# A change to a kernel

A Trainium2 kernel in raw Bass. Each change is traced through the code before it is run; then its result is given, and at the end why.

## The inputs

From the reference program:

~~~python
D_MODEL = 2048
BATCH = 1
SEQ = 256
DEPTH = 1
D_MIX = D_MODEL
SB_HEAD_DIM = 64
SB_WIDTH = D_MIX // 4
SB_HEADS = SB_WIDTH // SB_HEAD_DIM
SSM_WIDTH = D_MIX // 4
SSM_GROUP_CH = 16
SSM_GROUPS = SSM_WIDTH // SSM_GROUP_CH
SSM_STATE = 64
DIFF_WIDTH = D_MIX - SB_WIDTH - SSM_WIDTH
DIFF_HEAD_DIM = 64
DIFF_V_DIM = 2 * DIFF_HEAD_DIM
DIFF_HEADS = DIFF_WIDTH // DIFF_V_DIM
IN_COLS = 3 * SB_WIDTH + SSM_WIDTH + 3 * DIFF_WIDTH
N_GROUPS = 4
EXPERTS_PER_GROUP = 8
N_EXPERTS = N_GROUPS * EXPERTS_PER_GROUP
TOP_K_IN_GROUP = 2
D_EXPERT = D_MODEL // 4
Q_BLOCK = 128
EPS = 1e-6
kernel_name = 'hybrid_sb_s5_diffattn_hmoe'
~~~

The reference program's inputs, by name, type and shape:

~~~text
x: float32 [1, 256, 2048]
norm_mix_g: float32 [1, 2048]
w_in: float32 [1, 2048, 5120]
sb_norm_g: float32 [1, 512]
ssm_lam_re: float32 [1, 32, 64]
ssm_lam_im: float32 [1, 32, 64]
ssm_b_re: float32 [1, 32, 64, 16]
ssm_b_im: float32 [1, 32, 64, 16]
ssm_c_re: float32 [1, 32, 16, 64]
ssm_c_im: float32 [1, 32, 16, 64]
ssm_d: float32 [1, 32, 16]
ssm_log_dt: float32 [1, 32]
ssm_w_glu: float32 [1, 512, 512]
ssm_b_glu: float32 [1, 512]
ssm_norm_g: float32 [1, 512]
diff_lq1: float32 [1, 64]
diff_lk1: float32 [1, 64]
diff_lq2: float32 [1, 64]
diff_lk2: float32 [1, 64]
diff_subln_g: float32 [1, 128]
w_out: float32 [1, 2048, 2048]
norm_ffn_g: float32 [1, 2048]
router_group_w: float32 [1, 2048, 4]
router_group_b: float32 [1, 4]
router_expert_w: float32 [1, 4, 2048, 8]
router_expert_b: float32 [1, 4, 8]
expert_w1: float32 [1, 32, 2048, 512]
expert_w3: float32 [1, 32, 2048, 512]
expert_w2: float32 [1, 32, 512, 2048]
final_norm_g: float32 [2048]
~~~

## The kernel

This version passes the check below. Parts that the changes do not touch are left out, as marked.

~~~python
import concourse.bass as bass
from concourse import mybir
from contextlib import ExitStack
import math
D = 2048
T = 256
P = 128
TB = T // P
DC = D // P
SBW = D // 4
SBH = SBW // 64
SSW = D // 4
# ... lines 13 to 16 left out
NG, EPG = 4, 8
NE = NG * EPG
DE = D // 4
EC = DE // P
# ... lines 21 to 27 left out
SLOT = 64
QE = P // SLOT
ITERS = NE // QE
PASSES = T // SLOT
EXTRA = 8
# ... lines 33 to 36 left out
OUT_UNITS = [[(8 * half + c, o) for c in range(8)] for o, half in ((0, 0), (1, 0))]
# ... lines 38 to 54 left out
def build(nc, x, norm_mix_g, w_in, sb_norm_g, lam_re, lam_im, b_re, b_im, c_re, c_im, ssm_d, log_dt,
          w_glu, b_glu, ssm_norm_g, lq1, lk1, lq2, lk2, subln_g, w_out, norm_ffn_g,
          rg_w, rg_b, re_w, re_b, e_w1, e_w3, e_w2, final_g, out):
    F = mybir.dt.float32
    BF = mybir.dt.bfloat16
# ... lines 60 to 65 left out
    with ctx:
        def sb(name, shape, dt=F):
            return ctx.enter_context(nc.sbuf_tensor(name, shape, dt))
        def sem(name):
            return ctx.enter_context(nc.semaphore(name))
        ring4_at = -(-nc.sbuf_base // 32) * 32
        ring4 = sb("ring4", [P, 4 * UW])
        reg_e = sb("reg_e", [P, 2 * UW])
# ... lines 74 to 79 stand in the diff
        act_lo = nc.alloc_sbuf_tensor_at("act_lo", [P, DC, T], R, offset=ring4_at + 4 * 2 * UW)
# ... lines 81 to 87 stand in the diff
            return (j + 4) % SLOTS_B
        def used(n_, k):
            return n_ * 6 + SLOTS_B + k
        def unit(s):
            return slot(s).rearrange("p (c n) -> p c n", n=512)
        def unit2(s):
            return slot(s).rearrange("p (c n) -> p c n", n=D)
        def v3(ap, b):
            return ap.rearrange("p (a b) -> p a b", b=b)
        xt = v3(reg_x[:, :], D)
        h_T = v3(reg_y[:, :], T)
        yT = v3(reg_y[:, :], T)
        xn = v3(reg_y[:, :], D)
# ... lines 101 to 103 left out
        s_ab = [reg_d[:, i * 1024:(i + 1) * 1024].rearrange("p (k r t) -> p k r t", k=2, t=T) for i in range(2)]
        s_v = [v3(reg_d[:, 2048 + i * 512:2560 + i * 512], T) for i in range(2)]
        s_w = v3(reg_d[:, 3072:3584], T)
        s_df = [reg_d[:, 3584 + i * 1024:4608 + i * 1024].rearrange("p (k r t) -> p k r t", k=2, t=T) for i in range(2)]
        s_s = [v3(reg_d[:, 5632 + i * 512:6144 + i * 512], T) for i in range(2)]
# ... lines 109 to 132 left out
        ident = sb("ident", [P, P])
        ones = sb("ones", [P, P])
        tri_neg = sb("tri_neg", [P, P])
        ones_neg = sb("ones_neg", [P, P])
        ident_b = sb("ident_b", [P, P], BF)
# ... lines 138 to 140 left out
        smask_b = sb("smask_b", [P, P], BF)
        stack2 = sb("stack2", [P, SLOT])
        rowm = sb("rowm", [P, 4])
        cmask = sb("cmask", [P, 2])
        iota_i = reg_s[:, 3072:3072 + SLOT].bitcast(I32)
        iota_s = sb("iota_s", [P, SLOT])
        prow = sb("prow", [DC, 4, P])
        pcol = sb("pcol", [P, 64])
        g_mix, g_ffn = pcol[:, 0:16], pcol[:, 16:32]
# ... lines 150 to 152 left out
        sw = sb("sw", [P, 24, ST])
        scol = sw[:, 19:24, :]
        pw = sb("pw", [P, 4, ST])
        dt2 = sb("dt2", [ST, 2])
        ki = sb("ki", [P, ST], I32)
        crT = sb("crT", [P, 2, ST, 32])
        lamv = sb("lamv", [P, 4, 64])
        lam_s = sb("lam_s", [P, 8])
        rmsc = sb("rmsc", [P, 16])
# ... lines 162 to 167 stand in the diff
            return (pj[b], pj[2 + b], at[2 + b], pj[b])[o]
        ring_in = [sem(f"ring_in{i}") for i in range(SLOTS_B)]
        row_hi = sem("row_hi")
        row_lo = sem("row_lo")
# ... lines 172 to 174 left out
        slot_free = sem("slot_free")
        x_in = [sem(f"x_in{i}") for i in range(2)]
        lam_in = sem("lam_in")
        par_in = sem("par_in")
        c_in = sem("c_in")
        lq_in = sem("lq_in")
# ... lines 181 to 186 stand in the diff
        b_zero = sem("b_zero")
        gchain = sem("gchain")
        vchain = sem("vchain")
        achain = sem("achain")
# ... lines 191 to 245 left out
        hn_s = sem("hn_s")
        h_hi = sem("h_hi")
# ... lines 248 to 255 left out
        rt_e = sem("rt_e")
        rk_done = sem("rk_done")
        rk_ready = sem("rk_ready")
        e_sel = sem("e_sel")
# ... lines 260 to 273 stand in the diff
        f_rs = sem("f_rs")
        f_out = sem("f_out")
        f_st = sem("f_st")
        block = ctx.enter_context(nc.Block())
        hi = reg_t[:, 0:2048].bitcast(BF).rearrange("p (b d) -> p b d", d=D)
        mid = reg_t[:, 2048:4096].bitcast(BF).rearrange("p (b d) -> p b d", d=D)
        lo = reg_s[:, 0:2048].bitcast(BF).rearrange("p (b d) -> p b d", d=D)
        lg = v3(reg_s[:, 2048:2048 + 2 * 36], 36)
        sel = v3(reg_s[:, 2128:2128 + 2 * NE], NE)
        selb = reg_s[:, 2256:2256 + NE].bitcast(BF).rearrange("p (b e) -> p b e", e=NE)
        x_cnt = reg_s[:, 2192:2192 + NE]
        x_q = v3(reg_s[:, 2288:2288 + 2 * NE], NE)
        rtmp = reg_s[:, 2352:2352 + 256]
        posx = v3(reg_s[:, 2608:2608 + 2 * (NE + EXTRA)], NE + EXTRA)
        gatx = v3(reg_s[:, 2688:2688 + 2 * (NE + EXTRA)], NE + EXTRA)
        pos, gat = posx[:, :, 0:NE], gatx[:, :, 0:NE]
        x_n = reg_s[:, 2768:2768 + NE]
        x_c = reg_s[:, 2800:2800 + NE]
        x_e = reg_s[:, 2832:2832 + NE]
# ... lines 293 to 295 left out
        x_in_e = v3(reg_s[:, 2900:2900 + EXTRA * NE], NE)
        x_t = reg_s[:, 3156:3156 + 2 * EXTRA * NE].rearrange("p (b x e) -> p b x e", b=2, e=NE)
# ... lines 298 to 300 left out
        r_goh, r_xg, r_ex, r_desc = r_(128, NG), r_(136, 5), r_(146, 5), rtmp[:, 156:164]
        r_big = rtmp[:, 164:228].rearrange("p (b k e) -> p b k e", b=2, e=EPG)
        xeT = v3(reg_y[:, 0:2048], P)
        a1 = reg_y[:, 2048:2560]
# ... lines 305 to 327 stand in the diff
            for b in range(TB):
                sp.dma_start(xt[:, b, :], x_v[:, b, :]).then_inc(x_in[b], 16)
            sp.dma_start(spar[:, 0, :], lam_re.rearrange("l (j h) n -> (l j) (h n)", h=2)).then_inc(lam_in, 16)
            sp.dma_start(spar[:, 1, :], lam_im.rearrange("l (j h) n -> (l j) (h n)", h=2)).then_inc(lam_in, 16)
            sp.dma_start(dt2[:, :], log_dt.rearrange("l (j h) -> (l j) h", h=2)).then_inc(lam_in, 16)
            sp.dma_start(prow[:, 0, :], norm_mix_g.rearrange("l (c p) -> (l c) p", p=P)).then_inc(par_in, 16)
            sp.dma_start(prow[:, 1, :], norm_ffn_g.rearrange("l (c p) -> (l c) p", p=P)).then_inc(par_in, 16)
            for i, r in enumerate((sb_norm_g, ssm_norm_g, b_glu)):
                sp.dma_start(prow[4 * i:4 * i + 4, 2, :], r.rearrange("l (c p) -> (l c) p", p=P)).then_inc(par_in, 16)
            sp.dma_start(prow[12:16, 2, :], ssm_d.rearrange("l (q g) c -> (l q) (g c)", q=4)).then_inc(par_in, 16)
            sp.dma_start(prow[0:1, 3, :], subln_g).then_inc(par_in, 16)
            def later_parameters():
                for k, (cn, c) in enumerate(((cnat, c_re), (cnat2, c_im))):
                    cv = c.rearrange("l (q g) c n -> (l g c) q n", q=4)
                    for d in range(2):
                        sp.dma_start(cn[:, :, d, :], cv).then_inc(c_in, 16)
                for i, r in enumerate((lq1, lk1, lq2, lk2)):
                    sp.dma_start(lamv[:, i, :], r.broadcast_to([P, 64])).then_inc(lq_in, 16)
                for k in range(NG):
# ... lines 347 to 352 stand in the diff
                s = n % SLOTS_A
                if n < 2 * NB:
                    c0 = BLOCKS[n // 2][2]
                    src = w_in_u[:, 8 * (n % 2):8 * (n % 2) + 8, c0:c0 + 512]
                else:
                    (c0, o), (c1, o1) = OUT_UNITS[n - 2 * NB][0], OUT_UNITS[n - 2 * NB][-1]
                    src = w_out_u[:, c0:c1 + 1, 512 * o:512 * o1 + 512]
                if n >= SLOTS_A:
                    sp.wait_ge(row_lo, 8 * (n - SLOTS_A + 1))
                sp.dma_start(slot(s).rearrange("p (c n) -> p c n", n=src.shape[-1]), src).then_inc(ring_in[s], 16)
                if n == 1:
                    later_parameters()
                if n == 12:
                    sp.wait_ge(bu_done, ST)
                    for b in range(TB):
                        sp.dma_start(xt[:, b, :], x_v[:, b, :]).then_inc(x2_in, 16)
            def item(n_, e):
                for k in range(6):
                    s = slot_of(k)
                    sp.wait_ge(slot_free, n_ * 6 + k + 1)
                    w = (w1_v, w3_v, w2_v)[k // 2]
                    src = w[:, ds(e, 1), k % 2, :, :]
                    sp.dma_start(unit(s) if k < 4 else unit2(s), src.rearrange("p e c n -> p (e c) n")).then_inc(ring_in[s], 16)
            with sp.Fori(0, NE) as e:
                item(e, e)
            sp.wait_ge(rk_ready, 2)
            extra = sp.value_load(n_extra[0:1, 0:1], min_val=0, max_val=EXTRA - 1)
# ... lines 380 to 382 left out
            for k in range(2 * TB):
                sp.wait_ge(f_out, k + 1)
                w = slice(D // 2 * (k % 2), D // 2 * (k % 2) + D // 2)
                sp.dma_start(out_v[:, k // 2, w], xt[:, k // 2, w]).then_inc(f_st, 16)
            sp.wait_ge(f_st, 16 * 2 * TB)
        @block.gpsimd
        def _(g):
# ... lines 390 to 428 left out
            def lows(done):
                while row[0] < min(done + BUFS, ROWS):
# ... lines 431 to 433 left out
                    G.tensor_tensor(w_lo[:, i % BUFS, :], unit(u % SLOTS_A)[:, c, :], w_hi[:, i % BUFS, :], ALU.subtract).then_inc(row_lo, 1)
# ... lines 435 to 448 left out
            def h_rest(u):
                g.wait_ge(h_hi, u + 1)
                G.tensor_tensor(piece(hr1, u), piece(hn, u), piece(hi, u), ALU.subtract).then_inc(h_r1, 1)
            def h_low(u):
                g.wait_ge(h_mid, u + 1)
                G.tensor_tensor(piece(lo, u), piece(hr1, u), piece(mid, u), ALU.subtract).then_inc(h_lo, 1)
# ... lines 455 to 459 left out
        def _(a):
            A = nc.scalar
            cp = ACT.Copy
            half = D // 2
            a.wait_ge(x_in[0], 16)
            A.activation(xn[:, 0, :], xt[:, 0, :], ACT.Square, accum_out=rmsc[:, 0:1]).then_inc(xsum, 1)
            a.wait_ge(x_in[1], 16)
            A.activation(xn[:, 1, 0:half], xt[:, 1, 0:half], ACT.Square, accum_out=rmsc[:, 14:15]).then_inc(xsum, 1)
            a.wait_ge(rstd_s, 1)
            A.activation(rmsc[:, 4:6], rmsc[:, 2:4], ACT.Sqrt).then_inc(achain, 1)
            a.wait_ge(rstd_s, 2)
            for i in range(2):
                w = slice(half * i, half * i + half)
                A.activation(xn[:, 0, w], xt[:, 0, w], cp, scale=rmsc[:, 6:7]).then_inc(xnorm, 1)
            row = [0]
            def highs(done):
                while row[0] < min(done + BUFS, ROWS):
# ... lines 477 to 482 left out
                    A.activation(w_hi[:, i % BUFS, :], unit(u % SLOTS_A)[:, c, :], cp).then_inc(row_hi, 1)
# ... lines 484 to 493 left out
            def evac(n_):
# ... lines 495 to 497 left out
                for k in range(2):
                    src = pj[2 * (n_ % 2) + k]
# ... lines 500 to 546 left out
            A.activation(rstd_t, at[2][:, 0:T], ACT.Sqrt, scale=1.0 / SSW, bias=lam_s[:, 6:7]).then_inc(nrt, 1)
            for hp in range(SBH // 2):
# ... lines 549 to 556 left out
                A.activation(sp_e[:, :, :], sp_a[:, :, :], ACT.Exp, scale=-1.0).then_inc(z_abs, 2)
# ... lines 558 to 568 left out
                A.activation(yT[:, hp, :], at[2][:, 0:T], cp).then_inc(sbo_evac, 1)
# ... lines 570 to 578 left out
            A.activation(rstd_t, at[3][:, 0:T], ACT.Sqrt, scale=1.0 / SBW, bias=lam_s[:, 6:7]).then_inc(nrt, 1)
# ... lines 580 to 593 left out
            def df_copy(h):
                a.wait_ge(d_pv, h + 1)
                A.activation(yT[:, 8 + h, :], at[3][:, (h % 2) * T:(h % 2) * T + T], cp).then_inc(d_y, 1)
# ... lines 597 to 605 left out
            def y_high(k):
# ... lines 607 to 609 left out
                A.activation(act_hi[:, 4 * k:4 * k + 4, :], yT[:, 4 * k:4 * k + 4, :], cp).then_inc(y_hi, 1)
# ... lines 611 to 636 left out
            def h_squares(k):
                a.wait_ge(h_add, TB * (k + 1))
# ... lines 639 to 642 left out
            def h_evac(n_):
                a.wait_ge(tr_done, DC // 2 + n_ + 1)
                for k in range(2):
                    c = 2 * n_ + k
                    last = A.activation(h_T[:, c, :], pj[2 + n_ % 2][:, k * T:(k + 1) * T], cp, scale=g_ffn[:, c:c + 1])
# ... lines 648 to 662 left out
            h_squares(3)
            h_evac(6)
            a.wait_ge(h_rs, 1)
            A.activation(rmsc[:, 4:6], rmsc[:, 2:4], ACT.Sqrt).then_inc(achain, 1)
# ... lines 667 to 674 stand in the diff
            for u in range(4):
                h_high(u)
            for u in range(4):
                h_middle(u)
            a.wait_ge(rt_m, 1)
# ... lines 680 to 699 stand in the diff
            extra = a.value_load(n_extra[0:1, 0:1], min_val=0, max_val=EXTRA - 1)
            with a.If(extra > 0):
                with a.Fori(0, extra) as x_:
# ... lines 703 to 709 stand in the diff
                a.wait_ge(f_rs, 2 * b + 1)
                A.activation(rmsc[:, 4 + b:5 + b], rmsc[:, 2 + b:3 + b], ACT.Sqrt).then_inc(f_sq, 1)
        @block.vector
        def _(v):
# ... lines 714 to 720 left out
            def exp_rows(dst, src, k, f, t, kint):
                link(V.tensor_scalar(dst, src, -87.0, 88.0, ALU.max, ALU.min))
                src = dst
                link(V.tensor_scalar(t, src, 1.0 / math.log(2.0), MAGIC, ALU.mult, ALU.add))
                link(V.tensor_scalar(k, t, MAGIC, -126.0, ALU.subtract, ALU.max))
                link(V.tensor_scalar(k, k, 127.0, None, ALU.min))
                link(V.scalar_tensor_tensor(f, k, -0.693359375, src, ALU.mult, ALU.add))
# ... lines 728 to 735 left out
            half = D // 2
            V.scalar_tensor_tensor(xn[:, 1, half:], xt[:, 1, half:], 1.0, xt[:, 1, half:], ALU.mult, ALU.mult,
                                   accum_out=rmsc[:, 15:16]).then_inc(xsum, 1)
            v.wait_ge(xsum, 3)
            link(V.tensor_tensor(rmsc[:, 1:2], rmsc[:, 14:15], rmsc[:, 15:16], ALU.add))
            V.tensor_scalar(rmsc[:, 2:4], rmsc[:, 0:2], 1.0 / D, EPS, ALU.mult, ALU.add).then_inc(rstd_s, 1)
            v.wait_ge(achain, 1)
            V.reciprocal(rmsc[:, 6:8], rmsc[:, 4:6]).then_inc(rstd_s, 1)
            v.wait_ge(rstd_s, 2)
            for i in range(2):
                w = slice(half * i, half * i + half)
                V.tensor_scalar(xn[:, 1, w], xt[:, 1, w], rmsc[:, 7:8], None, ALU.mult).then_inc(xnorm_v, 1)
            v.wait_ge(lam_in, 16 * 3)
            V.tensor_copy(spar[:, 2, :].rearrange("p (h n) -> p h n", h=2),
                          dt2[:, :].unsqueeze(2).broadcast_to([ST, 2, 64])).then_inc(sp_done, 1)
# ... lines 751 to 844 left out
            def s_tile(j):
# ... lines 846 to 864 left out
                V.tensor_tensor(st[:, 1, :], df[:, 0, 1, :], df[:, 1, 0, :], ALU.subtract).then_inc(s_state, 1)
# ... lines 866 to 916 left out
            def df_diff(h):
# ... lines 918 to 926 left out
                V.scalar_tensor_tensor(df_a[:, P:3 * P], df_p1[:, 0:T], ri[:, 2:3], df_t[:, P:3 * P],
                                       ALU.mult, ALU.subtract).then_inc(d_a, 1)
# ... lines 929 to 937 left out
            def y_low(k):
                v.wait_ge(y_hi, k + 1)
                w = slice(4 * k, 4 * k + 4)
                V.tensor_tensor(act_lo[:, w, :], yT[:, w, :], act_hi[:, w, :], ALU.subtract).then_inc(y_lo, 1)
# ... lines 942 to 955 left out
            v.wait_ge(x2_in, 16 * TB)
            for k in range(4):
                v.wait_ge(row_used, rows_out((5, 5, 6, 8)[k]))
                for b in range(TB):
                    w = slice(512 * k, 512 * k + 512)
                    V.tensor_tensor(xt[:, b, w], out_bank(k, b)[:, :], xt[:, b, w], ALU.add).then_inc(h_add, 1)
            v.wait_ge(tr_done, DC)
# ... lines 963 to 968 left out
            V.tensor_scalar(rmsc[:, 2:4], rmsc[:, 8:10], 1.0 / D, EPS, ALU.mult, ALU.add).then_inc(h_rs, 1)
            link(V.tensor_scalar(r_desc, iota_s[:, 0:EPG], -1.0, float(EPG), ALU.mult, ALU.add))
            v.wait_ge(achain, 2)
            V.reciprocal(rmsc[:, 10:12], rmsc[:, 4:6]).then_inc(h_rs, 1)
# ... lines 973 to 998 left out
            V.tensor_tensor(r_xg[:, :, NG:NG + 1], r_m2, r_m1, ALU.subtract).then_inc(rt_m, 1)
# ... lines 1000 to 1007 left out
            V.tensor_scalar(pos, pos, 1.0, None, ALU.subtract).then_inc(rk_ready, 1)
            v.wait_ge(rk_ready, 1)
            def extra_items():
                link(V.tensor_scalar(x_n, x_cnt, float(SLOT), None, ALU.is_gt))
                for k in range(2, PASSES):
                    link(V.scalar_tensor_tensor(x_n, x_cnt, float(SLOT * k), x_n, ALU.is_gt, ALU.add))
                link(V.tensor_tensor_scan(x_e, ones[:, 0:NE], x_n, 0.0, ALU.mult, ALU.add))
                link(V.tensor_tensor(x_c, x_e, x_n, ALU.subtract))
                V.tensor_copy(n_extra, x_e[:, NE - 1:NE])
                o8, o9 = [P, EXTRA, NE], [P, TB, EXTRA, NE]
                c8, e8 = x_c.unsqueeze(1).broadcast_to(o8), x_e.unsqueeze(1).broadcast_to(o8)
                i8 = iota_s[:, 0:EXTRA].unsqueeze(2).broadcast_to(o8)
                V.tensor_tensor(x_in_e, i8, c8, ALU.is_ge)
                link(V.tensor_tensor(x_t[:, 1], i8, e8, ALU.is_lt))
                link(V.tensor_tensor(x_in_e, x_in_e, x_t[:, 1], ALU.mult))
                link(V.tensor_tensor(x_t[:, 0], x_in_e, iota_s[:, 0:NE].unsqueeze(1).broadcast_to(o8), ALU.mult))
                link(V.reduce_sum(x_id, x_t[:, 0], axis=AX))
                V.tensor_copy(ids, x_id)
                link(V.tensor_scalar(x_c, x_c, 1.0, float(SLOT), ALU.subtract, ALU.mult))
                link(V.tensor_tensor(x_q[:, :, :], pos, x_c.unsqueeze(1).broadcast_to([P, TB, NE]), ALU.add))
                x9 = x_in_e.unsqueeze(1).broadcast_to(o9)
                link(V.tensor_tensor(x_t, x9, x_q.unsqueeze(2).broadcast_to(o9), ALU.mult))
                link(V.reduce_sum(posx[:, :, NE:], x_t, axis=AX))
                V.scalar_tensor_tensor(posx[:, :, NE:], iota_s[:, 0:EXTRA].unsqueeze(1).broadcast_to([P, TB, EXTRA]), -float(SLOT),
                                       posx[:, :, NE:], ALU.mult, ALU.add)
                link(V.tensor_tensor(x_t, x9, gat.unsqueeze(2).broadcast_to(o9), ALU.mult))
# ... lines 1034 to 1040 stand in the diff
                    at_s = posx[:, b, ds(n0, nq)].unsqueeze(2).broadcast_to(ob3)
                    last = V.tensor_tensor(selS[:, b, 0:nq, :], at_s, iota_s[:, :].unsqueeze(1).broadcast_to(ob3), ALU.is_equal)
                last.then_inc(e_sel, 1)
            def select_weights(i_, n0, nq):
                ob3 = [P, nq, SLOT]
                v.wait_ge(e_sel, i_ + 1)
                for b in range(TB):
                    w = gatx[:, b, ds(n0, nq)].unsqueeze(2).broadcast_to(ob3)
                    last = V.tensor_tensor(selW[:, b, 0:nq, :], selS[:, b, 0:nq, :], w, ALU.mult)
                last.then_inc(e_selw, 1)
            select_slots(0, 0, QE)
            def h_low(u):
                v.wait_ge(h_mid, u + 1)
# ... lines 1054 to 1060 stand in the diff
            h_rest(3)
            h_low(2)
            def gates():
                v.wait_ge(rt_e, 1)
                ex2 = r_ex[:, :, NG:NG + 1]
                link(V.reduce_sum(r_gs, r_ex[:, :, 0:NG], axis=AX))
                link(V.scalar_tensor_tensor(r_dn, ex2, 1.0, r_gs, ALU.add, ALU.mult))
                link(V.reciprocal(r_w1, r_dn))
                link(V.tensor_tensor(r_w2, r_w1, ex2, ALU.mult))
                V.tensor_tensor(r_g8, r_e1, along(r_w1, EPG), ALU.mult)
# ... lines 1071 to 1118 stand in the diff
                link(V.reduce_sum(rmsc[:, 12 + b:13 + b], fin[:, 4 * b:4 * b + 4], axis=AX))
                V.tensor_scalar(rmsc[:, 2 + b:3 + b], rmsc[:, 12 + b:13 + b], 1.0 / D, EPS, ALU.mult, ALU.add).then_inc(f_rs, 1)
                v.wait_ge(f_sq, 2 * b + 2)
                V.reciprocal(rmsc[:, 6 + b:7 + b], rmsc[:, 4 + b:5 + b]).then_inc(f_rs, 1)
                v.wait_ge(f_rs, 2 * b + 2)
                for k in range(2):
                    w = slice(D // 2 * k, D // 2 * k + D // 2)
                    V.scalar_tensor_tensor(xt[:, b, w], xt[:, b, w], rmsc[:, 6 + b:7 + b], fg[:, w], ALU.mult, ALU.mult).then_inc(f_out, 1)
        @block.tensor
        def _(pe):
            M = nc.tensor.matmul
            TR = nc.tensor.transpose
            pe.wait_ge(cst, 1)
            for m in range(DC // 2):
# ... lines 1133 to 1142 left out
                if m == 1:
# ... lines 1144 to 1146 left out
                    TR(at[0][:, 48:49], prow[0:1, 3, :], ident[0:1, 0:1]).then_inc(pT_done, 1)
# ... lines 1148 to 1153 left out
            def b_transpose(n_):
# ... lines 1155 to 1159 left out
                TR(at[2 + n_ % 2][:, 0:P], bnat[:, k, 4 * q:4 * q + 4, :].rearrange("p a c -> p (a c)"), ident[:, :]).then_inc(bT_done, 1)
# ... lines 1161 to 1178 left out
            def project(part):
                n_ = part // 8
                kind = BLOCKS[n_][0]
                if part % 8 == 0:
                    if n_ >= 2:
                        pe.wait_ge(pj_evac, n_ - 1)
                    elif n_ == 0:
                        pe.wait_ge(tr_evac_v, DC // 2 - 2)
                banks = pj[2 * (n_ % 2):2 * (n_ % 2) + 2]
                for cc in (2 * (part % 8), 2 * (part % 8) + 1):
                    w = next_row()
                    if n_ == 0:
                        pe.wait_ge(tr_evac_v, cc // 2 + 1)
# ... lines 1192 to 1266 left out
            def df_scores(h):
# ... lines 1268 to 1278 left out
                M(at[1][:, :].rearrange("p (r k) -> p r k", r=2)[:, :, P:T], ident_b[:, :], mask_b[:, :, :],
                  start=False, stop=True, skip_group_check=True).then_inc(d_sc, 1)
# ... lines 1281 to 1287 left out
            def df_out(h):
# ... lines 1289 to 1295 left out
                M(o[:, P:T], dv[:, 1, h * P:(h + 1) * P], df_aT[:, T:T + P], start=False, stop=True,
                  skip_group_check=True).then_inc(d_pv, 1)
# ... lines 1298 to 1331 left out
            def out_rows(n_, which=range(8)):
                for i in which:
                    cc, o = OUT_UNITS[n_][i]
# ... lines 1335 to 1337 left out
                    pe.wait_ge(y_lo, cc // 4 + 1)
                    if n_ >= len(OUT_UNITS) - SLOTS_A and i == 7:
                        pe.sem_inc(slot_free, 1)
# ... lines 1341 to 1356 left out
            pe.sem_inc(slot_free, 2)
            def h_transpose(k):
                pe.wait_ge(h_add, TB * (k + 1))
                for m in (2 * k, 2 * k + 1):
                    if m >= 2:
                        pe.wait_ge(tr_evac, DC // 2 + m - 1)
# ... lines 1363 to 1367 left out
            def h_logits(k):
                pe.wait_ge(tr_evac, DC // 2 + 2 * k + 2)
# ... lines 1370 to 1388 left out
            pe.sem_inc(slot_free, 2)
# ... lines 1390 to 1393 left out
            M(at[1][:, 0:NE], before_b[:, :], selb[:, 0, :], start=True, stop=True)
            M(at[1][:, NE:2 * NE], before_b[:, :], selb[:, 1, :], start=True, stop=False)
            M(at[1][:, NE:2 * NE], ones_b[:, :], selb[:, 0, :], start=False, stop=True)
            M(at[2][:, 0:NE], ones_b[:, :], selb[:, 0, :], start=True, stop=False)
# ... lines 1398 to 1474 stand in the diff
        'router_expert_w', 'router_expert_b', 'expert_w1', 'expert_w3', 'expert_w2', 'final_norm_g']
_OUTS = [((1, T, D), 'float32')]
def kernel(**inputs):
    import numpy as _np
# ... lines 1479 to 1487 left out
    for i, (shape, dtype) in enumerate(_OUTS):
# ... lines 1489 to 1494 left out
~~~

## The check

Each version is built for the chip and then run in the instruction-level simulator with its race detector on. The run must end, and the outputs must be finite and agree with the reference within bounds. A version can fail by a data race, a semaphore race, a deadlock, NaN or inf, wrong values, a read of memory that it has not written, or a refusal by the build. The simulator fills memory that was never written with NaN and refuses most reads of bytes that still belong to an earlier tile.

## Change 1, to the kernel above

~~~diff
--- before.py
+++ after.py
@@ -74,6 +74,7 @@
         reg_x = sb("reg_x", [P, TB * D])
         reg_t_at = -(-nc.sbuf_base // 32) * 32
         reg_t = sb("reg_t", [P, DC * T])
+        reg_y_at = -(-nc.sbuf_base // 32) * 32
         reg_y = sb("reg_y", [P, DC * T])
         R = mybir.dt.float32r
         act_hi = nc.alloc_sbuf_tensor_at("act_hi", [P, DC, T], R, offset=reg_t_at)
@@ -81,7 +82,11 @@
         w_hi = nc.alloc_sbuf_tensor_at("w_hi", [P, BUFS, 512], R, offset=ring4_at + 4 * 3 * UW)
         w_lo = nc.alloc_sbuf_tensor_at("w_lo", [P, BUFS, 512], R, offset=ring4_at + 4 * (3 * UW + BUFS * 512))
         reg_s = sb("reg_s", [P, 4096])
+        reg_d_at = -(-nc.sbuf_base // 32) * 32
         reg_d = sb("reg_d", [P, 8192])
+        selT = nc.alloc_sbuf_tensor_at("selT", [P, T], R, offset=reg_y_at + 4 * 3584)
+        y_hi_t = nc.alloc_sbuf_tensor_at("y_hi_t", [P, D], R, offset=reg_d_at + 4 * 4096)
+        y_lo_t = nc.alloc_sbuf_tensor_at("y_lo_t", [P, D], R, offset=reg_d_at + 4 * 6144)
         def slot(s):
             return ring4[:, s * UW:(s + 1) * UW] if s < 4 else reg_e[:, (s - 4) * UW:(s - 3) * UW]
         def slot_of(j):
@@ -162,6 +167,8 @@
         dfc = sb("dfc", [P, 2, 16])
         rw = sb("rw", [P, DC, 4 + NE])
         rbias = sb("rbias", [P, 4 + NE])
+        g_rows = sb("g_rows", [P, DC])
+        g_slot = lamv[:, 3, 0:QE]
         psb = [ctx.enter_context(nc.psum_tensor(f"ps{i}", [P, 512], F)) for i in range(8)]
         pj, at = psb[0:4], psb[4:8]
         def out_bank(o, b):
@@ -181,6 +188,7 @@
         b_in = sem("b_in")
         glu_in = sem("glu_in")
         rw_in = sem("rw_in")
+        gr_in = sem("gr_in")
         x2_in = sem("x2_in")
         fg_in = sem("fg_in")
         cst = sem("cst")
@@ -260,14 +268,17 @@
         e_selw = sem("e_selw")
         e_gath = sem("e_gath")
         e_gev = sem("e_gev")
-        e_gt = sem("e_gt")
-        e_gtev = sem("e_gtev")
+        e_gs = sem("e_gs")
+        e_gsev = sem("e_gsev")
+        e_st = sem("e_st")
+        e_stev = sem("e_stev")
         e_a1 = sem("e_a1")
         e_a3 = sem("e_a3")
         e_hT = sem("e_hT")
         e_silu = sem("e_silu")
         e_h = sem("e_h")
-        e_yev = sem("e_yev")
+        e_yhi = sem("e_yhi")
+        e_ylo = sem("e_ylo")
         e_comb = sem("e_comb")
         e_acc = sem("e_acc")
         f_sq = sem("f_sq")
@@ -305,23 +316,23 @@
         a3 = reg_y[:, 2560:3072]
         hs = reg_y[:, 3072:3328]
         hT = v3(reg_y[:, 3328:3584], SLOT)
-        gT = reg_y[:, 3584:3840]
         selS = reg_y[:, 3840:3968].bitcast(BF).rearrange("p (b q s) -> p b q s", b=2, q=QE)
         selW = reg_s[:, 3840:4096].rearrange("p (b q s) -> p b q s", b=2, q=QE)
         hn = v3(reg_d[:, 0:4096], D)
         hr1 = v3(reg_d[:, 4096:8192], D)
         def piece(t, u):
-            return t[:, u % 2, D // 2 * (u // 2):D // 2 * (u // 2) + D // 2]
-        ye = reg_d[:, 4096:6144]
+            return t[:, u % 2, D // 2 * (u // 2):D // 2 * (u // 2) + D // 2].rearrange("p (c q) -> p c q", q=P)
+        def x_piece(u):
+            return xt[:, u % 2, :].rearrange("p (q c) -> p c q", c=DC)[:, 8 * (u // 2):8 * (u // 2) + 8, :]
         fg = reg_d[:, 0:2048]
-        junk = (reg_d[:, 2048:4096], reg_d[:, 6144:8192])
+        junk = (reg_d[:, 2048:4096], reg_y[:, 0:2048])
         fin = dfc[:, 0, 0:8]
         w_in_u = w_in.rearrange("l (c p) n -> p (l c) n", p=P)
         w_out_u = w_out.rearrange("l (c p) n -> p (l c) n", p=P)
         x_v = x.rearrange("o (b p) d -> p (o b) d", p=P)
         out_v = out.rearrange("o (b p) d -> p (o b) d", p=P)
-        w1_v = e_w1.rearrange("l e (h c p) n -> p (l e) h c n", h=2, p=P)
-        w3_v = e_w3.rearrange("l e (h c p) n -> p (l e) h c n", h=2, p=P)
+        w1_v = e_w1.rearrange("l e (p h c) n -> p (l e) h c n", h=2, p=P)
+        w3_v = e_w3.rearrange("l e (p h c) n -> p (l e) h c n", h=2, p=P)
         w2_v = e_w2.rearrange("l e (h c p) n -> p (l e) h c n", h=2, p=P)
         @block.sync
         def _(sp):
@@ -347,6 +358,7 @@
                     sp.dma_start(rw[:, :, NG + EPG * k:NG + EPG * (k + 1)],
                                  re_w[:, k].rearrange("l (c p) e -> p (l c) e", p=P)).then_inc(rw_in, 16)
                 sp.dma_start(rw[:, :, 0:NG], rg_w.rearrange("l (c p) e -> p (l c) e", p=P)).then_inc(rw_in, 16)
+                sp.dma_start(g_rows[:, :], norm_ffn_g.rearrange("l (p c) -> p (l c)", p=P)).then_inc(gr_in, 16)
                 sp.dma_start(rbias[:, 0:NG], rg_b.broadcast_to([P, NG])).then_inc(rw_in, 16)
                 sp.dma_start(rbias[:, NG:], re_b.rearrange("l g e -> l (g e)").broadcast_to([P, NE])).then_inc(rw_in, 16)
             for n in range(UNITS_A):
@@ -667,8 +679,8 @@
             a.wait_ge(h_rs, 2)
             def h_high(u):
                 if u < 2:
-                    A.activation(piece(hn, u), piece(xt, u), cp, scale=rmsc[:, 10 + u % 2:11 + u % 2]).then_inc(hn_s, 1)
-                A.activation(piece(hi, u), piece(xt, u), cp, scale=rmsc[:, 10 + u % 2:11 + u % 2]).then_inc(h_hi, 1)
+                    A.activation(piece(hn, u), x_piece(u), cp, scale=rmsc[:, 10 + u % 2:11 + u % 2]).then_inc(hn_s, 1)
+                A.activation(piece(hi, u), x_piece(u), cp, scale=rmsc[:, 10 + u % 2:11 + u % 2]).then_inc(h_hi, 1)
             def h_middle(u):
                 a.wait_ge(h_r1 if u < 2 else h_r1_v, u % 2 + 1)
                 A.activation(piece(mid, u), piece(hr1, u), cp).then_inc(h_mid, 1)
@@ -680,20 +692,26 @@
             A.activation(r_ex, r_xg, ACT.Exp).then_inc(rt_e, 1)
             a.wait_ge(h_r1, 2)
             a.dma_start(fg, final_g.unsqueeze(0).broadcast_to([P, D])).then_inc(fg_in, 16)
+            def a_silu(n_):
+                a.wait_ge(e_hT, n_ + 1)
+                a.wait_ge(e_h, n_ + 1)
+                A.activation(hs, psb[2][:, 0:256], ACT.Silu).then_inc(e_silu, 1)
+            def a_up(n_):
+                a.wait_ge(slot_free, used(n_, 2))
+                a.wait_ge(e_hT, n_ + 1)
+                A.activation(a1, psb[0][:, :], cp).then_inc(e_a1, 1)
+            def a_down(i_, n_, q):
+                a.wait_ge(slot_free, used(n_, 6))
+                a.wait_ge(e_comb, i_ * 8 + 1)
+                for k in range(4):
+                    A.activation(y_hi_t[64 * q:64 * q + 64, 512 * k:512 * k + 512],
+                                 psb[3 + k // 2][64 * (k % 2):64 * (k % 2) + 64, :], cp).then_inc(e_yhi, 1)
             def a_items(i_, n0, nq):
                 for q in range(nq):
-                    n_ = n0 + q
-                    a.wait_ge(slot_free, used(n_, 2))
-                    a.wait_ge(e_hT, n_ + 1)
-                    A.activation(a1, psb[0][:, :], cp).then_inc(e_a1, 1)
-                    a.wait_ge(e_hT, n_ + 2)
-                    a.wait_ge(e_h, n_ + 1)
-                    A.activation(hs, psb[2][:, 0:256], ACT.Silu).then_inc(e_silu, 1)
-                    a.wait_ge(slot_free, used(n_, 6))
-                    a.wait_ge(e_comb, i_ * 8 + 1)
-                    for b in range(2):
-                        last = A.activation(ye[64 * q:64 * q + 64, 512 * b:512 * b + 512], psb[3][64 * b:64 * b + 64, :], cp)
-                    last.then_inc(e_yev, 1)
+                    a_up(n0 + q)
+                    a.wait_ge(e_hT, n0 + q + 2)
+                    a_silu(n0 + q)
+                    a_down(i_, n0 + q, q)
             with a.Fori(0, ITERS) as it:
                 a_items(it, it * QE, QE)
             a.wait_ge(rk_ready, 2)
@@ -703,7 +721,7 @@
                     a_items(x_ + ITERS, x_ + NE, 1)
             for b in range(TB):
                 for c in range(4):
-                    a.wait_ge(e_acc, (extra + (ITERS - 1)) * 8 + 4 * b + c + 1)
+                    a.wait_ge(e_acc, (extra + (ITERS - 1)) * 8 + 4 * b + c + 2)
                     w = slice(512 * c, 512 * c + 512)
                     last = A.activation(junk[b][:, w], xt[:, b, w], ACT.Square, accum_out=fin[:, 4 * b + c:4 * b + c + 1])
                 last.then_inc(f_sq, 1)
@@ -1034,7 +1052,9 @@
                 V.reduce_sum(gatx[:, :, NE:], x_t, axis=AX).then_inc(rk_ready, 1)
                 v.wait_ge(rk_ready, 2)
             v.sem_inc(e_h, 1)
-            gfb = g_ffn.unsqueeze(2).broadcast_to([P, DC, P])
+            v.sem_inc(e_acc, 1)
+            v.wait_ge(gr_in, 16)
+            gfb = g_rows[:, :].unsqueeze(2).broadcast_to([P, DC, P])
             def select_slots(i_, n0, nq):
                 ob3 = [P, nq, SLOT]
                 for b in range(TB):
@@ -1054,7 +1074,7 @@
                 V.tensor_tensor(piece(lo, u), piece(hr1, u), piece(mid, u), ALU.subtract).then_inc(h_lo_v, 1)
             def h_rest(u):
                 v.wait_ge(h_hi, u + 1)
-                V.scalar_tensor_tensor(piece(hr1, u), piece(xt, u), rmsc[:, 10 + u % 2:11 + u % 2], piece(hi, u),
+                V.scalar_tensor_tensor(piece(hr1, u), x_piece(u), rmsc[:, 10 + u % 2:11 + u % 2], piece(hi, u),
                                        ALU.mult, ALU.subtract).then_inc(h_r1_v, 1)
             h_rest(2)
             h_low(0)
@@ -1071,48 +1091,73 @@
                 link(V.tensor_tensor(r_t8, r_e2, along(r_w2, EPG), ALU.mult))
                 link(V.tensor_tensor(r_g8, r_g8, r_t8, ALU.add))
                 link(V.tensor_tensor(gat4, by_group(r_g8), g4, ALU.mult))
-            def v_items(i_, n0, nq, first=False):
-                ns = nq * SLOT
+            def v_gather(i_, ns):
                 for k in range(4):
                     v.wait_ge(e_gath, i_ * 4 + k + 1)
-                    V.tensor_tensor(xeT[:, 4 * k:4 * k + 4, 0:ns], v3(psb[4 + k % 2][:, :], P)[:, :, 0:ns],
+                    V.tensor_tensor(xeT[:, 4 * k:4 * k + 4, 0:ns], v3(psb[(0, 1, 5, 0)[k]][:, :], P)[:, :, 0:ns],
                                     gfb[:, 4 * k:4 * k + 4, 0:ns], ALU.mult).then_inc(e_gev, 1)
-                if first:
-                    gates()
-                    select_weights(0, 0, QE)
-                    extra_items()
-                for q in range(nq):
-                    n_ = n0 + q
-                    v.wait_ge(slot_free, used(n_, 4))
-                    v.wait_ge(e_hT, n_ + 1)
-                    V.tensor_copy(a3, psb[1][:, :]).then_inc(e_a3, 1)
-                    v.wait_ge(e_silu, n_ + 1)
-                    V.tensor_tensor(hT[:, :, :], v3(psb[2][:, 256:512], SLOT), v3(hs, SLOT), ALU.mult).then_inc(e_h, 1)
-                    if q == 0:
-                        v.wait_ge(e_gt, i_ + 1)
-                        V.tensor_copy(gT[0:ns, :], psb[6][0:ns, 0:256]).then_inc(e_gtev, 1)
-                        select_slots(i_ + 1, n0 + nq, nq)
-                        select_weights(i_ + 1, n0 + nq, nq)
-                    v.wait_ge(slot_free, used(n_, 6))
-                    v.wait_ge(e_comb, i_ * 8 + 1)
-                    for b in range(2):
-                        last = V.tensor_copy(ye[64 * q:64 * q + 64, 1024 + 512 * b:1536 + 512 * b],
-                                             psb[4][64 * b:64 * b + 64, :])
-                    last.then_inc(e_yev, 1)
-                for k in range(8):
+            def v_gates(i_):
+                v.wait_ge(e_gs, i_ + 1)
+                V.tensor_copy(g_slot, psb[7][:, 0:QE]).then_inc(e_gsev, 1)
+                v.wait_ge(e_gsev, i_ + 1)
+            def v_up(n_, q):
+                v.wait_ge(slot_free, used(n_, 4))
+                v.wait_ge(e_hT, n_ + 1)
+                V.tensor_scalar(a3, psb[1][:, :], g_slot[:, q:q + 1], None, ALU.mult).then_inc(e_a3, 1)
+            def v_hidden(n_):
+                v.wait_ge(e_silu, n_ + 1)
+                V.tensor_tensor(hT[:, :, :], v3(psb[2][:, 256:512], SLOT), v3(hs, SLOT), ALU.mult).then_inc(e_h, 1)
+            def v_down(n_, q):
+                for k in range(4):
+                    v.wait_ge(e_yhi, n_ * 4 + k + 1)
+                    w = slice(512 * k, 512 * k + 512)
+                    last = V.tensor_tensor(y_lo_t[64 * q:64 * q + 64, w], psb[3 + k // 2][64 * (k % 2):64 * (k % 2) + 64, :],
+                                           y_hi_t[64 * q:64 * q + 64, w], ALU.subtract)
+                last.then_inc(e_ylo, 1)
+            def v_add(i_, ks):
+                for k in ks:
                     b, c = k // 4, k % 4
                     v.wait_ge(e_comb, i_ * 8 + k + 2)
                     w = slice(512 * c, 512 * c + 512)
                     V.tensor_tensor(xt[:, b, w], psb[6 + k % 2][:, :], xt[:, b, w], ALU.add).then_inc(e_acc, 1)
+            def v_select(i_, n1, nq):
+                v.wait_ge(e_st, i_ + 1)
+                V.tensor_copy(selT[:, :], psb[5][:, 0:T]).then_inc(e_stev, 1)
+                select_slots(i_ + 1, n1, nq)
+                select_weights(i_ + 1, n1, nq)
+            def v_items(i_, n0, nq, first=False):
+                if first:
+                    v_gather(0, P)
+                    gates()
+                    select_weights(0, 0, QE)
+                    extra_items()
+                    v_gates(0)
+                else:
+                    v_add(i_ - 1, (0, 1, 2, 3))
+                v_up(n0, 0)
+                if not first:
+                    v_add(i_ - 1, (4, 5))
+                v_hidden(n0)
+                if not first:
+                    v_add(i_ - 1, (6, 7))
+                v_select(i_, n0 + nq, nq)
+                v_down(n0, 0)
+                if nq == 2:
+                    v_up(n0 + 1, 1)
+                    v_hidden(n0 + 1)
+                v_gather(i_ + 1, nq * SLOT)
+                v_gates(i_ + 1)
+                if nq == 2:
+                    v_down(n0 + 1, 1)
             v_items(0, 0, QE, first=True)
             with v.Fori(1, ITERS) as it:
                 v_items(it, it * QE, QE)
+            V.memset(selS[:, :, 1, :], 0.0)
             extra = v.value_load(n_extra[0:1, 0:1], min_val=0, max_val=EXTRA - 1)
-            v.wait_ge(e_comb, ITERS * 8 + 1)
-            V.memset(gT[SLOT:, :], 0.0)
             with v.If(extra > 0):
                 with v.Fori(0, extra) as x_:
                     v_items(x_ + ITERS, x_ + NE, 1)
+            v_add(extra + (ITERS - 1), range(8))
             v.wait_ge(fg_in, 16)
             for b in range(TB):
                 v.wait_ge(f_sq, 2 * b + 1)
@@ -1398,77 +1443,120 @@
             M(at[2][:, 0:NE], ones_b[:, :], selb[:, 1, :], start=False, stop=True).then_inc(rk_done, 1)
             pe.sem_inc(e_hT, 1)
             pe.sem_inc(e_comb, 1)
-            pe.sem_inc(e_yev, 1)
             def landed(n_, k):
                 s = slot_of(k)
                 base = 16 * (UNITS_A // SLOTS_A) if s < SLOTS_A else 0
                 pe.wait_ge(ring_in[s], n_ * 16 + base + 16)
                 return s
-            def pe_items(i_, n0, nq):
-                ns = nq * SLOT
+            def gather(i_, ns, first=False):
                 pe.wait_ge(e_sel, i_ + 1)
                 for c in range(DC):
-                    if c % 8 == 0:
+                    bank = (0, 1, 5, 0)[c // 4]
+                    if first and c % 8 == 0:
                         pe.wait_ge(h_lo, c // 8 + 1)
                         pe.wait_ge(h_lo_v, c // 8 + 1)
-                    if c % 4 == 0 and c >= 8:
-                        pe.wait_ge(e_gev, i_ * 4 + c // 4 - 1)
+                    if c == 12:
+                        pe.wait_ge(e_gev, i_ * 4 + 1)
                     k = 0
                     for part in (hi, mid, lo):
                         for b in range(TB):
-                            last = M(psb[4 + (c // 4) % 2][:, (c % 4) * P:(c % 4) * P + ns], part[:, b, c * P:(c + 1) * P],
-                                     selS[:, b, 0:nq, :].rearrange("p q s -> p (q s)"), start=k == 0, stop=k == 5)
+                            last = M(psb[bank][:, (c % 4) * P:(c % 4) * P + ns], part[:, b, c * P:(c + 1) * P],
+                                     selS[:, b, 0:ns // SLOT, :].rearrange("p q s -> p (q s)"), start=k == 0, stop=k == 5)
                             k += 1
                     if c % 4 == 3:
                         last.then_inc(e_gath, 1)
+            def gates(i_, nq):
+                pe.wait_ge(e_selw, i_ + 1)
+                for q in range(nq):
+                    for b in range(TB):
+                        for k in range(2):
+                            last = M(psb[7][64 * k:64 * k + 64, q:q + 1], selW[:, b, q, :], ones[:, 0:1],
+                                     start=b == 0 and q == 0, stop=b == 1, skip_group_check=True)
+                last.then_inc(e_gs, 1)
+            def up(n_, q, m, halves):
+                for half in halves:
+                    s = landed(n_, 2 * m + half)
+                    for c in range(8):
+                        cc = 8 * half + c
+                        i = c % 2
+                        last = M(psb[m][64 * i:64 * i + 64, :], xeT[:, cc, 64 * q:64 * q + 64], unit(s)[:, c, :],
+                                 start=cc < 2, stop=cc >= DC - 2)
+                    last.then_inc(slot_free, 1)
+            def turn(n_):
+                for m, (ready, src) in enumerate(((e_a1, a1), (e_a3, a3))):
+                    pe.wait_ge(ready, n_ + 1)
+                    for f in range(EC):
+                        last = M(psb[2][:, 256 * m + 64 * f:256 * m + 64 * f + 64], src[:, f * P:(f + 1) * P], stack2[:, :],
+                                 start=True, stop=True)
+                last.then_inc(e_hT, 1)
+            def down(n_):
+                pe.wait_ge(e_h, n_ + 2)
+                for half in range(2):
+                    s = landed(n_, 4 + half)
+                    for f in range(2):
+                        for i in range(4):
+                            last = M(psb[3 + i // 2][64 * (i % 2):64 * (i % 2) + 64, :], hT[:, 2 * half + f, :],
+                                     unit2(s)[:, f, 512 * i:512 * i + 512],
+                                     start=half == 0 and f == 0, stop=half == 1 and f == 1)
+                    last.then_inc(slot_free, 1)
+            def combine(i_, ks):
+                for k in ks:
+                    b, c = k // 4, k % 4
+                    w = slice(512 * c, 512 * c + 512)
+                    if k >= 2:
+                        pe.wait_ge(e_acc, i_ * 8 + k)
+                    M(psb[6 + k % 2][:, :], selT[:, b * P:b * P + P], y_hi_t[:, w], start=True, stop=False)
+                    M(psb[6 + k % 2][:, :], selT[:, b * P:b * P + P], y_lo_t[:, w], start=False, stop=True).then_inc(e_comb, 1)
+            def slots_to_rows(i_):
                 pe.wait_ge(e_gev, i_ * 4 + 4)
-                for q in range(nq):
-                    n_ = n0 + q
-                    for m in range(2):
-                        for half in range(2):
-                            s = landed(n_, 2 * m + half)
-                            for c in range(8):
-                                cc = 8 * half + c
-                                i = c % 2
-                                last = M(psb[m][64 * i:64 * i + 64, :], xeT[:, cc, 64 * q:64 * q + 64], unit(s)[:, c, :],
-                                         start=cc < 2, stop=cc >= DC - 2)
-                            last.then_inc(slot_free, 1)
-                    for m, (ready, src) in enumerate(((e_a1, a1), (e_a3, a3))):
-                        pe.wait_ge(ready, n_ + 1)
-                        for f in range(EC):
-                            last = M(psb[2][:, 256 * m + 64 * f:256 * m + 64 * f + 64], src[:, f * P:(f + 1) * P], stack2[:, :],
-                                     start=True, stop=True)
-                    last.then_inc(e_hT, 1)
-                    if q == 0:
-                        pe.wait_ge(e_selw, i_ + 1)
-                        for b in range(TB):
-                            last = TR(psb[6][:, b * P:b * P + P], selW[:, b, :, :].rearrange("p q s -> p (q s)"), ident[:, :])
-                        last.then_inc(e_gt, 1)
-                    pe.wait_ge(e_h, n_ + 2)
-                    pe.wait_ge(e_yev, n_ * 2 + 1)
-                    for half in range(2):
-                        s = landed(n_, 4 + half)
-                        for f in range(2):
-                            for i in range(4):
-                                last = M(psb[3 + i // 2][64 * (i % 2):64 * (i % 2) + 64, :], hT[:, 2 * half + f, :],
-                                         unit2(s)[:, f, 512 * i:512 * i + 512],
-                                         start=half == 0 and f == 0, stop=half == 1 and f == 1)
-                        last.then_inc(slot_free, 1)
-                pe.wait_ge(e_gtev, i_ + 1)
-                pe.wait_ge(e_yev, n0 * 2 + 2 * nq + 1)
-                for k in range(8):
-                    b, c = k // 4, k % 4
-                    if k >= 2:
-                        pe.wait_ge(e_acc, i_ * 8 + k - 1)
-                    M(psb[6 + k % 2][:, :], gT[:, b * P:b * P + P], ye[:, 512 * c:512 * c + 512],
-                      start=True, stop=True).then_inc(e_comb, 1)
-            with pe.Fori(0, ITERS) as it:
+                for b in range(TB):
+                    last = M(psb[5][:, b * P:b * P + P], selS[:, b, :, :].rearrange("p q s -> p (q s)"), ident_b[:, :],
+                             start=True, stop=True)
+                last.then_inc(e_st, 1)
+            def pe_items(i_, n0, nq, first=False):
+                pe.wait_ge(e_gev, i_ * 4 + 4)
+                up(n0, 0, 0, (0, 1))
+                if first:
+                    gates(0, QE)
+                else:
+                    pe.wait_ge(e_stev, i_)
+                    pe.wait_ge(e_ylo, n0)
+                    pe.wait_ge(e_gsev, i_ + 1)
+                    combine(i_ - 1, (0, 1))
+                up(n0, 0, 1, (0,))
+                if not first:
+                    combine(i_ - 1, (2, 3))
+                up(n0, 0, 1, (1,))
+                if not first:
+                    combine(i_ - 1, (4, 5))
+                turn(n0)
+                if not first:
+                    combine(i_ - 1, (6, 7))
+                slots_to_rows(i_)
+                down(n0)
+                if nq == 2:
+                    up(n0 + 1, 1, 0, (0, 1))
+                    up(n0 + 1, 1, 1, (0, 1))
+                    turn(n0 + 1)
+                pe.wait_ge(e_stev, i_ + 1)
+                gather(i_ + 1, nq * SLOT)
+                pe.wait_ge(e_acc, i_ * 8 + 1)
+                gates(i_ + 1, nq)
+                if nq == 2:
+                    pe.wait_ge(e_ylo, n0 + 1)
+                    down(n0 + 1)
+            gather(0, P, first=True)
+            pe_items(0, 0, QE, first=True)
+            with pe.Fori(1, ITERS) as it:
                 pe_items(it, it * QE, QE)
             pe.wait_ge(rk_ready, 2)
             extra = pe.value_load(n_extra[0:1, 0:1], min_val=0, max_val=EXTRA - 1)
             with pe.If(extra > 0):
                 with pe.Fori(0, extra) as x_:
                     pe_items(x_ + ITERS, x_ + NE, 1)
+            pe.wait_ge(e_stev, extra + ITERS)
+            pe.wait_ge(e_ylo, extra + NE)
+            combine(extra + (ITERS - 1), range(8))
 _INS = ['x', 'norm_mix_g', 'w_in', 'sb_norm_g', 'ssm_lam_re', 'ssm_lam_im', 'ssm_b_re', 'ssm_b_im', 'ssm_c_re',
         'ssm_c_im', 'ssm_d', 'ssm_log_dt', 'ssm_w_glu', 'ssm_b_glu', 'ssm_norm_g', 'diff_lq1', 'diff_lk1',
         'diff_lq2', 'diff_lk2', 'diff_subln_g', 'w_out', 'norm_ffn_g', 'router_group_w', 'router_group_b',
~~~

### Trace

1. The hunks, in order.
- Addresses: `reg_y_at`, `reg_d_at`. New float32r tensors: `selT` over reg_y 3584:3840, `y_hi_t` over reg_d 4096:6144, `y_lo_t` over reg_d 6144:8192.
- `g_rows` [P,16] is new; `g_slot` aliases `lamv[:, 3, 0:2]`.
- Semaphores: `gr_in`, `e_gs`, `e_gsev`, `e_st`, `e_stev`, `e_yhi`, `e_ylo` in; `e_gt`, `e_gtev`, `e_yev` out.
- Views: `gT` and `ye` go, `piece` becomes 3-D, `x_piece` is strided, `junk[1]` moves to reg_y 0:2048, and w1/w3 rows are ordered `(p h c)`.
- Sync: one DMA into `g_rows`.
- ScalarE: `h_high` reads `x_piece`; items are split into up, silu and down; final e_acc wait is +2.
- VectorE: e_acc base 1, gather from banks 0,1,5,0, gates scale a3, `y_lo_t`, delayed adds, and a `selS` memset.
- TensorE: gather, gates (bank 7), transpose of selS (bank 5), delayed combine (banks 6, 7).

2. Feature order. `x_piece` is `(q c) -> c q`, so hi chunk c at column q holds feature 16q+c. `w1_v` places d = 16p+8h+c on partition p, chunk 8h+c. `g_rows` is `(p c)`, so `g_rows[p,c]` is g[16p+c]. All three agree. The w2 view and the router's `h_T` and `g_ffn` are untouched. `v.wait_ge(gr_in, 16)` precedes the first use of `gfb`. Pieces keep their places in hi, mid, lo and hr1, so the h_lo and h_lo_v counts still cover chunks 0-7 and 8-15. x_piece now spans all of xt's columns; `a.wait_ge(h_rs, 2)` follows the row statistics, hence every h_add.

3. Aliases. y_hi_t and y_lo_t cover hr1. y_hi_t's first writer is `a_down(0,0,0)` after `slot_free` used(0,6), a TensorE increment issued after the first gather, which waited for h_lo 2 and h_lo_v 2; y_lo_t's is `v_down(0,0)`, which follows `a_down(0,0,0)` through e_yhi. The lo pieces are made from hr1, so those reads are over. selT takes gT's old bytes. junk[1] covers xeT: its last writer is VectorE's last `v_gather`, and ScalarE's e_acc wait needs a VectorE add issued after it. lamv's readers are in lines left out; whether any runs late cannot be seen.

4. Gather banks. `bank = (0, 1, 5, 0)`. Bank 0 reuse at c=12 waits e_gev 4i+1, which is the read of k=0. Can gather(i+1) overwrite bank 0 or 1 before a1 or a3 are taken? `turn` waits e_a1 and e_a3 for n+1 and precedes the gather. Bank 5: `slots_to_rows(i)` waits e_gev 4i+4; the gather waits e_stev i+1. Next item's `up` into bank 0 waits e_gev 4(i+1)+4. VectorE writes xeT only after e_gath, behind all `up` reads. The initial use of bank 5 for ranks ends before e_sel 1.

5. Bank 7 gates. For q=0,b=0 both halves start, on partitions 0-63 and 64-127. By the Trainium skill's PSUM page a start clears bits over the bank by written quadrants, so the halves do not disturb each other. q=0,b=1 adds; q=1,b=0 finds its bit clear and overwrites; q=1,b=1 adds. Each partition 64k+s receives slot s's gate, matching the two partial sums in bank 1. `tensor_scalar` reads `g_slot[:, q:q+1]` behind a wait on e_gsev.

6. selT and combine. selS is [token, slot], multiplied by ident_b: out is [slot, token], 0 or 1. It is the stationary operand for [slot, D] data, giving [token, D]. Two starts in bank 5 at disjoint columns clear bits only. The matmul operands are both float32r and written under float32r names; hi+lo keeps accuracy. y_lo's subtract reads PSUM at partition 64(k%2) and SBUF at 64q. Is that refused? The Vector page's check compares SBUF inputs; only one is in SBUF, so it and the different-quadrant hang do not apply.

7. Counts, i=0. e_hT, e_comb, e_h and e_acc start at 1. TensorE: gather(0), up(0), gates(0), turn(0) gives e_hT 2, slots_to_rows gives e_st 1, and down(0) waits e_h 2. VectorE: v_gather(0), gates, weights, v_gates(0), v_up(0), v_hidden(0) gives e_h 2, then v_select(0) and v_down(0). ScalarE: a1, silu at e_hT 2, and a_down at e_comb 1 with e_yhi 1..4. Item 1 repeats; `pe.wait_ge(e_acc, 1)` is met; down(1) waits e_ylo 1, so banks 3 and 4 are free.

8. Trip i=1. TensorE waits e_stev 1, e_ylo 2, e_gsev 2, all supplied by the end of v_items(0). combine k=2 waits e_acc 2, the first add. combine(4,5) waits e_acc 4 and 5, from `v_add(0, (0,1,2,3))`, which precedes v_up. turn waits e_a3 from v_up. combine(6,7) waits e_acc 6 and 7 from `v_add(4,5)`, before v_hidden. v_hidden needs silu, which needs turn, already issued. No cycle. k=0 is safe in bank 6: e_acc 1 was met with no earlier adds; for i=8 combine(7,0) follows e_acc 57, all 56 adds of items 0..6. ScalarE's `a_down(8)` waits e_comb 65, after all eight combines of item 7.

9. slot_free order stays six increments per item: up(n0) 4, down(n0) 2, up(n0+1) 4, down(n0+1) 2. The used() thresholds hold. hT is overwritten only after turn(n0+1), which follows down(n0); hs waits e_h; bank 2 is rewritten after e_h. ScalarE reading bank 3 partitions 64-127 while VectorE reads 0-63 is in different quadrants. The page says those do not collide.

10. selS and selW writes. select_slots(i+1) follows e_st i+1, after gather(i) and the transpose. selW(i) was read before e_gs i+1, awaited by v_gates(i). At i=15 indices 32,33 stay inside 40; the gather(16) reads what select_slots(16) wrote.

11. Tail, no extras. TensorE waits e_stev 16 and e_ylo 32, then combines item 15. v_down(31) follows v_gates(16), so e_ylo 32 also orders bank 7's read before k=1. The adds reach e_acc 129; ScalarE's last wait is 15*8+4+3+2 = 129.

12. Tail with extras. memset of selS q=1 follows gather(16) on VectorE; slots_to_rows(16) follows turn, which waits a later VectorE e_a3. Rows 64-127 of selT are then zero against old finite y. Suspicion: for nq=1, v_down precedes v_gather and v_gates. Final e_ylo extra+32 therefore does not cover the last `V.tensor_copy(g_slot, psb[7][:, 0:QE])`, and final `combine` k=1 writes bank 7 with no e_gsev wait. That is a true unordered pair, but only when extra > 0, meaning some expert holds over 64 tokens. With 256 tokens, two picks each, 32 experts, the mean is 16. The drawn routing is not printed, so this stays conditional.

13. Space and legality. g_rows adds 64 bytes and four more semaphores are net new; totals cannot be formed. Strided 3-D operands and 64-column outputs at partitions 0 and 64 are ordinary. GpSimd touches no PSUM.

14. Weighing. The one fault found needs an overflow item, unlikely at a mean of 16 against 64. The riskiest access on the ordinary path is combine k=1 into bank 7 beside the gates copy, closed by `pe.wait_ge(e_gsev, i_ + 1)` in the loop and by e_ylo 32 at the tail. The forecast is a pass, with a data race on bank 7 as the alternative.

Verdict before the run: it passes the check (chance of passing: 80 in 100).

### Result

The version failed with a data race.

~~~text
PsumBankConflict: PSUM bank conflict (core 0): DVE READ(ps7) and the earlier PE WRITE(ps7) both use PSUM bank 7, partitions 0-31, and nothing orders them: the earlier instruction is PE instruction #6386 and engine DVE is only synchronized with PE instructions through #6382.
Prior Instruction I-6936 :  PE Matmult out=[dt.float32@ps7_set:[[512, 128], [1, 512]]] in=[dt.float32r@y_lo_t_55_set+512:[[2048, 128], [1, 512]], dt.float32r@selT_53_set:[[256, 128], [1, 128]]] start_tensor_calc=False stop_tensor_calc=True tile_size=(128, 128) tile_position=(0, 0)  update:S[e_comb]++1
Current Instruction I-3074 : DVE TensorCopy wait:S[e_gs]>=R[DVE_tmp_3020] out=[dt.float32@lamv_set+192:[[256, 128], [1, 2]]] in=[dt.float32@ps7_set:[[512, 128], [1, 2]]]  update:S[e_gsev]++1
~~~

## Trying a fix

Step 12 found this: with `extra` above 0, DVE I-3074 is the last `g_slot` copy, and PE I-6936, #6386, is the final `combine` k=1 writing ps7, past the synchronized #6382. The final combine must wait for all `extra` + 17 counts of `e_gsev`.

~~~diff
--- before.py
+++ after.py
@@ -1557,4 +1557,5 @@
             pe.wait_ge(e_stev, extra + ITERS)
             pe.wait_ge(e_ylo, extra + NE)
+            pe.wait_ge(e_gsev, extra + (ITERS + 1))
             combine(extra + (ITERS - 1), range(8))
 _INS = ['x', 'norm_mix_g', 'w_in', 'sb_norm_g', 'ssm_lam_re', 'ssm_lam_im', 'ssm_b_re', 'ssm_b_im', 'ssm_c_re',
~~~

`v_gates(0)` plus one `v_gates(i_ + 1)` per item gives exactly `extra` + 17, so the wait covers the last copy. That copy needs only the gather and gates already issued, and it precedes the final `v_add`, so no cycle forms. No space or semaphore is added. The remaining risk is a value error or a later race in the overflow tail that the first fault hid; the counts there recount cleanly, so a pass is expected. Chance of passing: 89 in 100.

The patched version passed the check.

The run confirms that the `e_gsev` wait removes the reported conflict and that the overflow tail ends with outputs within bounds; the patched version was not run on a chip. The patch cures the fault. `combine` k=0 writes bank 6 and did not need this wait; k=1 did. After an ordinary last item `e_ylo` already covers the copy. No printed line shows another place to mend.

## Why change 1 failed

The deciding rule comes from the Trainium skill's PSUM page: two engines may not touch one bank and quadrant with nothing ordering them. Before the change bank 7, among the experts' items, held only the combine's output, guarded by `e_acc` for `k >= 2`; the gates went through bank 6, and `pe.wait_ge(e_gtev, i_ + 1)` stood before each combine. The last `g_slot` feeds no later item, but the page says overlapping accesses raise `PSUM_COLLISION`, status 1004. On a chip the run could end with that status; it was not run there.

The trace in hindsight. Step 12 found the exact pair and even the missing `e_gsev` wait, then set it aside: "this stays conditional". Step 14 called an overflow item "unlikely at a mean of 16 against 64". The mean is 16 however the tokens are routed; calling an overflow unlikely assumes near-even routing, which nothing printed supports. The mean does not give the load of the fullest of 32 experts, and extra > 0 needs only one expert above 64 tokens.

The kernel handles that case with `v.If(extra > 0)` and `pe.If(extra > 0)`. The ordering there is wrong in the printed code whatever the inputs are. The drawn inputs, which decide whether the branch runs, are not printed, so certainty was not available, but 80 was too high for a proven unordered pair. The reported pair can arise only with `extra` above 0, so the failed run shows that the branch did run.

The counts in steps 7, 8 and 11 stand on recount. The patched version passed with the one added wait, so no second fault was hidden behind the first in this check.

To carry over. When work is pipelined across items and drained after a loop, check the drain's waits against the last item of every form, here `nq == 1` as well as `nq == 2`, since the order of VectorE steps differs. Do not discount an unordered pair in a data-dependent branch by an average when the inputs are not printed.
